# A change to a kernel

A Trainium2 kernel in Tile. Each change is traced through the code before it is run; then its result is given, and at the end why.

## The inputs

From the reference program:

~~~python
D_MODEL = 1024
BATCH = 1
SEQ = 1024
DEPTH = 1
HEAD_DIM = 64
MLA_HEADS = 8
MLA_Q_RANK = 256
MLA_KV_RANK = 128
MLA_NOPE_DIM = 64
MLA_ROPE_DIM = 32
MLA_V_DIM = HEAD_DIM
ROPE_THETA = 10000.0
DIL_HEADS = 8
DIL_PAIRS = ((128, 1), (512, 4), (2048, 16))
DIL_BLOCK = 128
DIL_WIDTH = DIL_HEADS * HEAD_DIM
MLA_WIDTH = MLA_HEADS * MLA_V_DIM
MIX_WIDTH = MLA_WIDTH + DIL_WIDTH
IN_SPLITS = (MLA_Q_RANK, MLA_KV_RANK, MLA_ROPE_DIM, DIL_WIDTH, DIL_WIDTH, DIL_WIDTH)
IN_WIDTH = sum(IN_SPLITS)
D_FF = 2816
CONV_WIDTH = 3
Q_BLOCK = 128
DN_ALPHA = (2.0 * DEPTH) ** 0.25
DN_BETA = (8.0 * DEPTH) ** -0.25
LN_EPS = 1e-5
RMS_EPS = 1e-6
kernel_name = "hybrid_mla_dilated_swa_convffn_deepnorm"
_drawn_inputs = setup_inputs
def setup_inputs(seed: int = 0) -> dict:
    key = jax.random.key(seed)
    ks = jax.random.split(key, 17)
    f32 = jnp.float32
    x = jax.random.normal(ks[0], (BATCH, SEQ, D_MODEL), f32)
    col_scale = jnp.concatenate([jnp.ones((IN_WIDTH - DIL_WIDTH,), f32),
                                 jnp.full((DIL_WIDTH,), DN_BETA, f32)])
    w_in = jax.random.normal(ks[1], (D_MODEL, IN_WIDTH), f32) * D_MODEL ** -0.5 * col_scale
    g_cq = 1.0 + 0.02 * jax.random.normal(ks[2], (MLA_Q_RANK,), f32)
    g_ckv = 1.0 + 0.02 * jax.random.normal(ks[3], (MLA_KV_RANK,), f32)
    w_uq = jax.random.normal(ks[4], (MLA_Q_RANK, MLA_HEADS, MLA_NOPE_DIM + MLA_ROPE_DIM), f32) * MLA_Q_RANK ** -0.5
    w_uk = jax.random.normal(ks[5], (MLA_KV_RANK, MLA_HEADS, MLA_NOPE_DIM), f32) * MLA_KV_RANK ** -0.5
    w_uv = jax.random.normal(ks[6], (MLA_KV_RANK, MLA_HEADS, MLA_V_DIM), f32) * MLA_KV_RANK ** -0.5 * DN_BETA
    w_o = jax.random.normal(ks[7], (MIX_WIDTH, D_MODEL), f32) * MIX_WIDTH ** -0.5 * DN_BETA
    ln1_g = 1.0 + 0.02 * jax.random.normal(ks[8], (D_MODEL,), f32)
    ln1_b = 0.02 * jax.random.normal(ks[9], (D_MODEL,), f32)
    w_up = jax.random.normal(ks[10], (D_MODEL, 2 * D_FF), f32) * D_MODEL ** -0.5 * DN_BETA
    conv_w = jax.random.normal(ks[11], (CONV_WIDTH, 2 * D_FF), f32) * CONV_WIDTH ** -0.5
    conv_b = 0.01 * jax.random.normal(ks[12], (2 * D_FF,), f32)
    w_down = jax.random.normal(ks[13], (D_FF, D_MODEL), f32) * D_FF ** -0.5 * DN_BETA
    ln2_g = 1.0 + 0.02 * jax.random.normal(ks[14], (D_MODEL,), f32)
    ln2_b = 0.02 * jax.random.normal(ks[15], (D_MODEL,), f32)
    return {"x": x, "w_in": w_in, "g_cq": g_cq, "g_ckv": g_ckv, "w_uq": w_uq,
            "w_uk": w_uk, "w_uv": w_uv, "w_o": w_o, "ln1_g": ln1_g, "ln1_b": ln1_b,
            "w_up": w_up, "conv_w": conv_w, "conv_b": conv_b, "w_down": w_down,
            "ln2_g": ln2_g, "ln2_b": ln2_b}
def setup_inputs(seed=0):
    import zlib
    import numpy as np
    out = dict(_drawn_inputs(seed))
    spreads = {}
    factors = {'g_cq': 8.0,
     'g_ckv': 8.0,
     'ln1_g': 8.418,
     'ln1_b': 8.096,
     'conv_b': 27.479,
     'ln2_g': 23.723,
     'ln2_b': 23.681}
    for name, (base, spread) in spreads.items():
        noise = np.random.default_rng([zlib.crc32(name.encode()), seed]).standard_normal(out[name].shape)
        drawn = base * np.exp(spread * noise) if base else spread * noise
        out[name] = __import__('jax').numpy.asarray(drawn.astype(out[name].dtype))
    for name, factor in factors.items():
        out[name] = (out[name] * factor).astype(out[name].dtype)
    return out
~~~

## The kernel

This version passes the check below.

~~~python
import math
from itertools import islice
from contextlib import ExitStack
import numpy as np
import concourse.bass as bass
from concourse import mybir
F32 = mybir.dt.float32
I32 = mybir.dt.int32
F32R = mybir.dt.float32r
AF = mybir.ActivationFunctionType
ALU = mybir.AluOpType
S = 1024
DM = 1024
NT = S // 128
KT = DM // 128
FF = 2816
NF = FF // 128
HEADS = 8
ALPHA = 2.0 ** 0.25
LN_EPS = 1e-5
RMS_EPS = 1e-6
NEG = -1.0e30
def layer_kernel(tc, xT, xn, wqk, wv, wc, gc, wuq, wuk, wuv, wo, lnv, wup, cw, wdn,
                 ident_d, dtab_d, mask_d, cse_d, cso_d, krt_d, out):
    nc = tc.nc
    ctx = ExitStack()
    with ctx:
        ec = ctx.enter_context
        const = ec(tc.tile_pool(name="const", bufs=1))
        k4 = ec(tc.tile_pool(name="k4", bufs=34))
        rot = ec(tc.tile_pool(name="rot", bufs=2))
        small = ec(tc.tile_pool(name="small", bufs=5))
        ps = ec(tc.tile_pool(name="ps", bufs=1, space=bass.MemoryType.PSUM))
        dram = ec(tc.tile_pool(name="dram", bufs=1, space=bass.MemoryType.DRAM))
        def big(name, shape=(128, 1024), dt=F32):
            return k4.tile(list(shape), dt, tag="k4", name=name)
        def raw(name, shape=(128, 1024)):
            return rot.tile(list(shape), F32, tag="raw", bufs=2, name=name)
        region = {}
        def stage(name):
            if region:
                region["cm"].__exit__(None, None, None)
            region["cm"] = tc.tile_pool(name=name, bufs=2)
            region["pool"] = region["cm"].__enter__()
        def rt(name, tag, bufs=2, shape=(128, 1024), dt=F32):
            return region["pool"].tile(list(shape), dt, tag=tag, bufs=bufs, name=name)
        def tt(name):
            return rt(name, "T")
        def wt_tile(name, shape, dt=F32R):
            return rot.tile(list(shape), dt, tag="w", bufs=4, name=name)
        def quart(name, tag, shape=(128, 256)):
            return small.tile(list(shape), F32, tag=tag, bufs=2, name=name)
        def half(name, tag):
            return rt(name, tag, 2, (128, 512), F32R)
        def pS(name):
            return ps.tile([128, 1024], F32, tag="S", bufs=2, name=name)
        def pT(name):
            return ps.tile([128, 512], F32, tag="T", bufs=2, name=name)
        def pO(name):
            return ps.tile([128, 512], F32, tag="O", bufs=1, name=name)
        def pM(name):
            return ps.tile([128, 512], F32, tag="M", bufs=1, name=name)
        def split(hi, lo, src, eng=nc.vector):
            nc.scalar.activation(hi, src, AF.Copy)
            eng.tensor_tensor(lo, src, hi.bitcast(F32), op=ALU.subtract)
        def load_split(name, src, shape, alloc=wt_tile, eng=nc.vector):
            r = raw(name + "_r", shape)
            nc.sync.dma_start(r, src)
            hi = alloc(name + "_h", shape, dt=F32R)
            lo = alloc(name + "_l", shape, dt=F32R)
            split(hi, lo, r, eng)
            return hi, lo
        def mm3(acc, a, b, first, last):
            nc.tensor.matmul(acc, a[0], b[0], start=first, stop=False)
            nc.tensor.matmul(acc, a[0], b[1], start=False, stop=False)
            nc.tensor.matmul(acc, a[1], b[0], start=False, stop=last)
        def rsqrt(out, v, n, eps):
            x = small.tile([128, n], F32, tag="rx", bufs=2, name="rx")
            y = small.tile([128, n], F32, tag="ry", bufs=2, name="ry")
            t = small.tile([128, n], F32, tag="rt", bufs=2, name="rt")
            nc.vector.tensor_scalar(x, v, eps, None, op0=ALU.add)
            yi = y.bitcast(I32)
            nc.vector.tensor_scalar(yi, x.bitcast(I32), 1, None, op0=ALU.logical_shift_right)
            nc.vector.tensor_scalar(yi, yi, -1.0, float(0x5F3759DF), op0=ALU.mult, op1=ALU.add)
            nc.vector.tensor_scalar(x, x, -0.5, None, op0=ALU.mult)
            for i in range(3):
                nc.vector.tensor_tensor(t, y, y, op=ALU.mult)
                nc.vector.tensor_tensor(t, t, x, op=ALU.mult)
                nc.vector.scalar_tensor_tensor(out if i == 2 else y, t, 1.5, y, op0=ALU.add, op1=ALU.mult)
        ident = const.tile([128, 128], F32, name="ident")
        ones = const.tile([128, 128], F32, name="ones")
        gcs = const.tile([128, 3], F32, name="gcs")
        cws = const.tile([128, 2 * NF, 4], F32, name="cws")
        def load_constants():
            nc.sync.dma_start(ident, ident_d)
            nc.gpsimd.memset(ones, 1.0)
            nc.sync.dma_start(gcs, gc)
            nc.sync.dma_start(cws, cw)
        oT = [dram.tile([2, 8, 128, 256], F32, name=f"oT{j}") for j in range(4)]
        x1d = [dram.tile([128, DM], F32, name=f"x1d{t}") for t in range(NT)]
        class Head:
            def __init__(self, pair, par, ops, table, scale, vt, ready):
                self.ready = ready
                self.pair, self.par, self.ops, self.table, self.scale, self.vt = pair, par, ops, table, scale, vt
                self.P, self.T, self.acc = {}, {}, {}
            def scores(self, qb):
                W = (qb + 1) * 128
                sc = pS("sc")
                n = 1 if W <= 512 else 2
                w = W // n
                ops = self.ops()
                for i, (Q, K) in enumerate(ops):
                    for c in range(n):
                        nc.tensor.matmul(sc[:, c * 512:c * 512 + w], Q[:, qb * 128:qb * 128 + 128],
                                         K[:, c * w:c * w + w], start=(i == 0), stop=(i == len(ops) - 1))
                scv = sc.rearrange("p (a b) -> p a b", a=2)[:, :n, :w]
                tv = self.table()[:, 1024 - W:1024].rearrange("p (a b) -> p a b", a=n)
                m = small.tile([128, 1], F32, tag="m", name="m")
                p = rt("p", f"P{qb}", 1, (128, W))
                pv = p.rearrange("p (a b) -> p a b", a=n)
                nc.vector.tensor_tensor_reduce(out=pv, in0=scv, in1=tv, scale=self.scale(qb), scalar=3.0e38,
                                               op0=ALU.add, op1=ALU.min, accum_out=m)
                den = small.tile([128, 1], F32, tag="den", name="den")
                nc.scalar.activation(p, p, AF.Exp, bias=m, scale=-1.0, accum_out=den)
                rden = small.tile([128, 1], F32, tag="rden", name="rden")
                nc.vector.reciprocal(rden, den)
                nc.gpsimd.tensor_scalar(p, p, rden, 1.0, op0=ALU.mult, op1=ALU.mult)
                self.P[qb] = p
                return len(ops) * n * max(0.107, w / 2370.0)
            def turn(self, j, b):
                T = pT("T")
                n, plan = 0, []
                for kb in (2 * b, 2 * b + 1):
                    qs = [q for q in (2 * j, 2 * j + 1) if q >= kb]
                    plan.append((kb, n, 128 * len(qs)))
                    for q in qs:
                        nc.tensor.transpose(T[:, n:n + 128], self.P[q][:, kb * 128:kb * 128 + 128], ident)
                        n += 128
                ph, pl = half("ph", "ph"), half("pl", "pl")
                split(ph[:, :n], pl[:, :n], T[:, :n])
                self.T[j, b] = ph, pl, plan
                return n / 1170.0
            def mix(self, j, b):
                if b == 0:
                    self.acc[j] = pO("acc")
                acc = self.acc[j]
                ph, pl, plan = self.T.pop((j, b))
                cost = 0.0
                for kb, o, w in plan:
                    dst = acc[:, 256 - w:256]
                    nc.tensor.matmul(dst, self.vt(kb), ph[:, o:o + w], start=(kb == 0), stop=False)
                    nc.tensor.matmul(dst, self.vt(kb), pl[:, o:o + w], start=False, stop=(kb == 2 * j + 1))
                    cost += 0.216
                if b == j:
                    o = quart("o", "o")
                    nc.scalar.activation(o, acc[:, :256], AF.Copy)
                    r = slice(64 * self.par, 64 * self.par + 64)
                    for i in range(2):
                        nc.sync.dma_start(oT[j][i, self.pair, r, :], o[64 * i:64 * i + 64, :])
                return cost
        ORDER = (3, 0, 2, 1)
        def pieces(j):
            t = [("turn", b) for b in range(j + 1)]
            x = [("mix", b) for b in range(j + 1)]
            q = [("scores", 0), ("scores", 1)]
            if j == 0:
                return [t[0], q[0], q[1], x[0]]
            r = [t[0], q[0], t[1], x[0], q[1]]
            for b in range(2, j + 1):
                r += [t[b], x[b - 1]]
            return r + [x[j]]
        def run(gen):
            for _ in gen:
                pass
        def chain(*gens):
            for g in gens:
                yield from g
        def attend(heads, fill_of):
            n = len(heads)
            stream = [(i, j) for i in range(n - 2) for j in ORDER]
            stream += [(n - 2, 3), (n - 2, 0), (n - 1, 3), (n - 2, 2), (n - 1, 2), (n - 2, 1), (n - 1, 0), (n - 1, 1)]
            for q in (0, 1):
                heads[0].scores(2 * stream[0][1] + q)
            credit = 0.0
            for k, (i, j) in enumerate(stream):
                h = heads[i]
                if (i < n - 1 and j == 3) or (i, j) == (n - 2, 2):
                    fill, share, whole = fill_of(i, j)
                nxt = stream[k + 1] if k + 1 < len(stream) else None
                ahead = stream[k + 2] if k + 2 < len(stream) else None
                if ahead and ahead[1] == 3 and whole:
                    run(fill)
                for what, b in pieces(j):
                    if what == "scores":
                        if nxt is None:
                            continue
                        while not heads[nxt[0]].ready():
                            credit -= next(fill)
                        credit += share * heads[nxt[0]].scores(2 * nxt[1] + b)
                    elif what == "turn":
                        credit += share * h.turn(j, b)
                    else:
                        credit += share * h.mix(j, b)
                    while credit > 0:
                        c = next(fill, None)
                        if c is None:
                            credit = 0.0
                        elif c == 0.0:
                            break
                        else:
                            credit -= c
            run(fill)
        dq = {}
        def evac_qk(h, g, acc):
            c = slice(g * 512, g * 512 + 512)
            f = rt("stage", "st", 2, (128, 512))
            nc.scalar.activation(f, acc, AF.Copy)
            for i in range(2):
                if g == 0:
                    dq[h, i] = big(f"d{i}", (128, 1024), F32R)
                t = dq[h, i]
                a, b = slice(64 * i, 64 * i + 64), slice(64 - 64 * i, 128 - 64 * i)
                nc.scalar.activation(t[a, c], f[a, :], AF.Copy)
                nc.vector.tensor_tensor(t[b, c], f[a, :], t[a, c].bitcast(F32), op=ALU.subtract)
        def swap_q(h):
            t = dq[h, 0]
            u = big("dqs", (128, 1024), F32R)
            nc.gpsimd.dma_start(u[0:64, :], t[64:128, :])
            nc.gpsimd.dma_start(u[64:128, :], t[0:64, :])
            dq[h, 2] = u
        xh, xl = [], []
        def load_x(kt, parts=1):
            r = raw("x_r")
            h, l = big("xh", dt=F32R), big("xl", dt=F32R)
            n = S // parts
            for i in range(parts):
                s = slice(i * n, i * n + n)
                nc.sync.dma_start(r[:, s], xT[kt * 128:kt * 128 + 128, s])
                split(h[:, s], l[:, s], r[:, s])
            xh.append(h)
            xl.append(l)
        def x3(kt, s):
            return xh[kt][:, s], xl[kt][:, s]
        def load_slab(i):
            return load_split("wqk", wqk[i], (128, KT, 128))
        def w3(wt, kt):
            return wt[0][:, kt, :], wt[1][:, kt, :]
        def in_qk(h, pacc):
            wt = load_slab(h)
            for g in range(2):
                acc = pacc("acc_qk")
                for kt in range(KT):
                    mm3(acc, w3(wt, kt), x3(kt, slice(g * 512, g * 512 + 512)), kt == 0, kt == KT - 1)
                    if kt % 2:
                        yield 1.3
                evac_qk(h, g, acc)
            swap_q(h)
        vf, vd = [], {}
        def split_v(pr):
            vd[pr] = [big("vd", (128, 4, 2, 128), F32R) for _ in range(2)]
            for i in range(2):
                f = vf[pr][:, 4 * i:4 * i + 4, :].rearrange("p t (h e) -> p t h e", h=2)
                split(vd[pr][i][:, :, :, 0:64], vd[pr][i][:, :, :, 64:128], f)
        def all_banks(name):
            s0, s1, t0, t1, o, m = pS(name), pS(name), pT(name), pT(name), pO(name), pM(name)
            return [t0, t1, m, o, s0[:, :512], s0[:, 512:], s1[:, :512], s1[:, 512:]]
        stage("att")
        vf += [big("vf", (128, NT, 128)) for _ in range(4)]
        accs = all_banks("acc_v")
        for kt in range(KT):
            if kt == 0:
                r, wt = raw("wv_r", (128, 2, 512)), (wt_tile("wv_h", (128, 2, 512)), wt_tile("wv_l", (128, 2, 512)))
                nc.sync.dma_start(r[:, 0], wv[0][:, 0])
                split(wt[0][:, 0], wt[1][:, 0], r[:, 0])
                load_x(0, 4)
                nc.sync.dma_start(r[:, 1], wv[0][:, 1])
                split(wt[0][:, 1], wt[1][:, 1], r[:, 1])
            else:
                if kt % 2 == 0:
                    wt = load_split("wv", wv[kt // 2], (128, 2, 512))
                load_x(kt)
            if kt == 2:
                load_constants()
            for t in range(NT):
                mm3(accs[t], x3(kt, slice(t * 128, t * 128 + 128)), w3(wt, kt % 2), kt == 0, kt == KT - 1)
        for t in range(NT):
            for pr in range(4):
                a, o = accs[t][:, pr * 128:pr * 128 + 128], vf[pr][:, t, :]
                if pr % 2:
                    nc.vector.tensor_copy(o, a)
                else:
                    nc.scalar.activation(o, a, AF.Copy)
        cT, cf = {}, {}
        KE, KO = {}, {}
        rs = const.tile([128, 8], F32, name="rs")
        rq = const.tile([128, 8], F32, name="rq")
        def in_c():
            ms = const.tile([128, 3, 8], F32, name="ms")
            for i in (2, 3, 0, 1):
                wt = load_split("wc", wc[i], (128, KT, 128))
                cf[i] = big("cf")
                if i == 3:
                    krt = tt("krt")
                    nc.sync.dma_start(krt, krt_d)
                for g in range(2):
                    s = slice(g * 512, g * 512 + 512)
                    acc = pT("acc_c")
                    for kt in range(KT):
                        mm3(acc, w3(wt, kt), x3(kt, s), kt == 0, kt == KT - 1)
                    f = rt("stage", "st", 2, (128, 512))
                    if i == 3:
                        nc.vector.tensor_tensor(f[0:64], acc[0:64], krt[0:64, s], op=ALU.mult)
                        nc.vector.tensor_tensor(acc[64:128], acc[64:128], krt[64:128, s], op=ALU.mult)
                        nc.vector.tensor_tensor(cf[i][0:64, s], acc[64:128], f[0:64], op=ALU.add)
                        nc.vector.tensor_tensor(cf[i][64:128, s], acc[64:128], f[0:64], op=ALU.add)
                        continue
                    nc.scalar.activation(cf[i][:, s], acc, AF.Copy, scale=gcs[:, i:i + 1])
                    nc.scalar.activation(f, acc, AF.Square)
                    T = pM("Tms")
                    for q in range(4):
                        nc.tensor.matmul(T[:, q:q + 1], f[:, q * 128:q * 128 + 128], ones[:, 0:1],
                                         start=True, stop=True)
                    nc.vector.tensor_copy(ms[:, i, 4 * g:4 * g + 4], T[:, 0:4])
                mv = small.tile([128, 8], F32, tag="mvc", bufs=1, name="mvc")
                if i == 1:
                    nc.vector.tensor_tensor(mv, ms[:, 0, :], ms[:, 1, :], op=ALU.add)
                    nc.vector.tensor_scalar(mv, mv, 1.0 / 256.0, None, op0=ALU.mult)
                    rsqrt(rq, mv, 8, RMS_EPS)
                    nc.vector.tensor_scalar(rq, rq, -1.0 / math.sqrt(96.0), None, op0=ALU.mult)
                if i == 2:
                    nc.vector.tensor_scalar(mv, ms[:, 2, :], 1.0 / 128.0, None, op0=ALU.mult)
                    rsqrt(rs, mv, 8, RMS_EPS)
            for g in range(2):
                s = slice(g * 512, g * 512 + 512)
                dg = rt("dg", "st", 2, (128, 4, 128))
                T = pO("Tbc")
                for q in range(4):
                    nc.gpsimd.tensor_scalar(dg[:, q], ident, rs[:, 4 * g + q:4 * g + q + 1], 1.0,
                                            op0=ALU.mult, op1=ALU.mult)
                    nc.tensor.matmul(T[:, q * 128:q * 128 + 128], ones, dg[:, q], start=True, stop=True)
                nc.vector.tensor_tensor(cf[2][:, s], cf[2][:, s], T, op=ALU.mult)
        in_c()
        split_v(0)
        run(in_qk(0, pT))
        L = {}
        def mla_prepare():
            L["mask"] = big("mask")
            nc.sync.dma_start(L["mask"], mask_d)
            for i, d in enumerate((cse_d, cso_d)):
                L["cs", i] = big("cs")
                nc.sync.dma_start(L["cs", i], d)
            L["uq"] = [load_split("uq", wuq[i], (128, 1024), big) for i in range(2)]
            uv = load_split("uv", wuv, (128, 512), big)
            L["uk"] = load_split("uk", wuk, (128, 512), big)
            for i in (2, 0, 1):
                cT[i] = (big("cTh", dt=F32R), big("cTl", dt=F32R))
                split(cT[i][0], cT[i][1], cf[i])
                yield 0.8
            for i in range(2):
                KE[i], KO[i] = big("KE", dt=F32R), big("KO", dt=F32R)
            for K, r in ((KE, slice(64, 128)), (KO, slice(0, 64))):
                split(K[0][r], K[1][r], cf[3][r])
                yield 0.8
            ckv = cT[2]
            vm = [[big("vm", (128, 2, 4, 128), F32R) for _ in range(4)] for _ in range(2)]
            L["v"] = vm
            for t in range(NT):
                acc = pM("acc_vm")
                s = slice(t * 128, t * 128 + 128)
                mm3(acc, (ckv[0][:, s], ckv[1][:, s]), (uv[0], uv[1]), True, True)
                f = rt("stage", "st", 2, (128, 512))
                nc.scalar.activation(f, acc, AF.Copy)
                acc = f
                for i in range(2):
                    a = acc[:, i * 256:i * 256 + 256].rearrange("p (h e) -> p h e", h=4)
                    o = vm[i][t // 2][:, t % 2]
                    split(o[:, :, 0:64], o[:, :, 64:128], a)
                yield 0.65
        def mla_qk(h):
            uk, uq, ckv = L["uk"], L["uq"], cT[2]
            c = slice((h // 2) * 128, (h // 2) * 128 + 128)
            for g in range(2):
                s = slice(g * 512, g * 512 + 512)
                acc = pM("acc_k")
                mm3(acc, (uk[0][:, c], uk[1][:, c]), (ckv[0][:, s], ckv[1][:, s]), True, True)
                K, r = (KO, slice(64, 128)) if h % 2 else (KE, slice(0, 64))
                split(K[0][r, s], K[1][r, s], acc[r, :])
                yield 0.65
            c = slice(h * 128, h * 128 + 128)
            qh, ql = big("qh", dt=F32R), big("ql", dt=F32R)
            L["q", h] = qh, ql
            qf = tt("qf")
            for g in range(2):
                s = slice(g * 512, g * 512 + 512)
                acc = pM("acc_q")
                for b in range(2):
                    mm3(acc, (uq[b][0][:, c], uq[b][1][:, c]), (cT[b][0][:, s], cT[b][1][:, s]), b == 0, b == 1)
                nc.vector.tensor_tensor(qf[:, s], acc, L["cs", h % 2][:, s], op=ALU.mult)
                nc.scalar.activation(qh[:, s], qf[:, s], AF.Copy)
                nc.gpsimd.tensor_tensor(ql[:, s], qf[:, s], qh[:, s].bitcast(F32), op=ALU.subtract)
                yield 1.3
            L["done", h] = True
        tabs = {}
        def load_tab(h):
            tabs[h] = tt("tab")
            nc.sync.dma_start(tabs[h], dtab_d[h])
        def dil_head(h):
            return Head(4 + h // 2, h % 2,
                        lambda: [(dq[h, 0], dq[h, 1]), (dq[h, 2], dq[h, 1])], lambda: tabs[h],
                        lambda qb: -0.125, lambda kb: vd[h // 2][kb // 4][:, kb % 4, h % 2, :],
                        lambda: (h, 2) in dq and h // 2 in vd)
        def mla_head(h):
            K = KO if h % 2 else KE
            return Head(h // 2, h % 2,
                        lambda: [(L["q", h][0], K[0]), (L["q", h][0], K[1]), (L["q", h][1], K[0])],
                        lambda: L["mask"], lambda qb: rq[:, qb:qb + 1],
                        lambda kb: L["v"][h // 4][kb // 2][:, kb % 2, h % 4, :],
                        lambda: ("done", h) in L)
        wos = []
        def load_wo(n):
            while n and len(wos) < 8:
                wos.append(load_split("wo", wo[len(wos)], (128, 1024), big, nc.gpsimd))
                n -= 1
        def lead_in():
            for h in range(1, 8):
                if h % 2 == 0:
                    split_v(h // 2)
                    yield 0.8
                yield from in_qk(h, pM)
            yield from mla_prepare()
            yield from mla_qk(0)
        lead = lead_in()
        def fill_of(i, j):
            if i < 8:
                if i + 1 < 8:
                    load_tab(i + 1)
                return lead, 1.1, i == 7
            h = i - 8
            if j == 2:
                return early(), 1.2, False
            if h >= 4:
                load_wo((2, 2, 4)[h - 4])
            return mla_qk(h + 1), 0.4, True
        def load_ln(i):
            r = []
            for k in range(2):
                t = big("lnv")
                nc.sync.dma_start(t, lnv[2 * i + k:2 * i + k + 1, :].to_broadcast([128, DM]))
                r.append(t)
            return r
        def layer_norm(hx, gb, parts=1, dst=None):
            st = small.tile([128, 2, 6], F32, tag="st", name="st")
            for c in range(2):
                nc.vector.bn_stats(st[:, c, :], hx[:, c * 512:c * 512 + 512])
            mv = small.tile([128, 2], F32, tag="mv", name="mv")
            nc.vector.bn_aggr(mv, st)
            rs = small.tile([128, 1], F32, tag="rs1", name="rs1")
            rsqrt(rs, mv[:, 1:2], 1, LN_EPS)
            for a in range(0, DM, DM // parts):
                c = slice(a, a + DM // parts)
                nc.vector.scalar_tensor_tensor(hx[:, c], hx[:, c], mv[:, 0:1], gb[0][:, c],
                                               op0=ALU.subtract, op1=ALU.mult)
            for a in range(0, DM, DM // parts):
                c = slice(a, a + DM // parts)
                nc.vector.scalar_tensor_tensor(hx[:, c], hx[:, c], rs, gb[1][:, c], op0=ALU.mult, op1=ALU.add)
                if dst is not None:
                    nc.sync.dma_start(dst[:, c], hx[:, c])
        def load_o(t):
            hs = []
            for i in range(2):
                hs.append(raw("ot", (128, 8, 128)))
                nc.sync.dma_start(hs[i], oT[t // 2][i, :, :, (t % 2) * 128:(t % 2) * 128 + 128]
                                  .rearrange("r p t -> p r t"))
            nc.gpsimd.tensor_tensor(hs[0], hs[0], hs[1], op=ALU.add)
            oh, ol = wt_tile("oh", (128, 8, 128)), wt_tile("ol", (128, 8, 128))
            split(oh, ol, hs[0])
            return oh, ol
        def project(acc, o, c):
            s = slice(c * 512, c * 512 + 512)
            for pr in range(8):
                mm3(acc, (o[0][:, pr, :], o[1][:, pr, :]), (wos[pr][0][:, s], wos[pr][1][:, s]), pr == 0, pr == 7)
                if pr % 2:
                    yield 1.3
        def residual1(hx, xr, acc, c):
            s = slice(c * 512, c * 512 + 512)
            nc.vector.scalar_tensor_tensor(hx[:, s], xr[:, s], ALPHA, acc, op0=ALU.mult, op1=ALU.add)
        first = []
        def early():
            load_wo(8)
            for t in (6, 7):
                o = load_o(t)
                hx = big("hx")
                nc.sync.dma_start(hx, xn[t * 128:t * 128 + 128, :])
                first.append((t, hx))
                yield 0.0
                for c in range(2):
                    acc = pM("acc_o")
                    yield from project(acc, o, c)
                    residual1(hx, hx, acc, c)
        load_tab(0)
        attend([dil_head(h) for h in range(8)] + [mla_head(h) for h in range(8)], fill_of)
        stage("ffn")
        ln1 = load_ln(0)
        x1T = [[(big("x1h", (128, 2, 512), F32R), big("x1l", (128, 2, 512), F32R)) for _ in range(4)]
               for _ in range(2)]
        def turn_x1(t, hx):
            layer_norm(hx, ln1, 1, x1d[t])
            g, tq = t // 4, t % 4
            for c in range(2):
                T = pT("Tx")
                for i in range(4):
                    nc.tensor.transpose(T[:, i * 128:i * 128 + 128],
                                        hx[:, (4 * c + i) * 128:(4 * c + i) * 128 + 128], ident)
                for kp in range(2):
                    h, l = x1T[g][2 * c + kp]
                    src = T[:, kp * 256:kp * 256 + 256].rearrange("p (a b) -> p a b", a=2)
                    split(h[:, :, tq * 128:tq * 128 + 128], l[:, :, tq * 128:tq * 128 + 128], src)
        for a in first:
            turn_x1(*a)
        for t in (4, 5, 0, 1, 2, 3):
            o = load_o(t)
            xr = rt("xr", "A", 4)
            nc.sync.dma_start(xr, xn[t * 128:t * 128 + 128, :])
            acc = pS("acc_o")
            hx = rt("hx", "y", 3)
            for c in range(2):
                run(project(acc[:, c * 512:c * 512 + 512], o, c))
            for c in range(2):
                residual1(hx, xr, acc[:, c * 512:c * 512 + 512], c)
            turn_x1(t, hx)
        act = []
        def up(i):
            wt = load_split("wup", wup[i], (128, KT, 128))
            acc = pS("acc_u")
            for g in (1, 0):
                for kt in range(KT):
                    h, l = x1T[g][kt // 2]
                    mm3(acc[:, g * 512:g * 512 + 512], w3(wt, kt), (h[:, kt % 2, :], l[:, kt % 2, :]),
                        kt == 0, kt == KT - 1)
            y = rt("y", "y", 3)
            nc.scalar.activation(y, acc, AF.Identity, scale=cws[:, i, 2:3], bias=cws[:, i, 3:4])
            nc.vector.scalar_tensor_tensor(y[:, 1:], acc[:, :S - 1], cws[:, i, 1:2], y[:, 1:],
                                           op0=ALU.mult, op1=ALU.add)
            nc.vector.scalar_tensor_tensor(y[:, 2:], acc[:, :S - 2], cws[:, i, 0:1], y[:, 2:],
                                           op0=ALU.mult, op1=ALU.add)
            return y
        for f in range(NF):
            ya = up(2 * f)
            yg = up(2 * f + 1)
            nc.scalar.activation(yg, yg, AF.Gelu_apprx_tanh)
            a = big("act") if f < 18 else rt("act", "A", 4)
            nc.vector.tensor_tensor(a, ya, yg, op=ALU.mult)
            act.append(a)
        ln2 = load_ln(1)
        TAIL = 4
        def residual(t, acc):
            xr = rt("x1r", "y", 3)
            nc.sync.dma_start(xr, x1d[t])
            hx = big("h2")
            for c in range(2):
                s = slice(c * 512, c * 512 + 512)
                nc.vector.scalar_tensor_tensor(hx[:, s], xr[:, s], ALPHA, acc[c], op0=ALU.mult, op1=ALU.add)
            return hx
        def finish(t, hx):
            layer_norm(hx, ln2, 2 if t == NT - 1 else 1, out[t * 128:t * 128 + 128, :])
        pending = []
        for g in range(2):
            banks = all_banks("acc_d")
            accs = [banks[2 * i:2 * i + 2] for i in range(4)]
            def down(f, tq, wt, ah, al, cs=(0, 1)):
                s = slice(tq * 128, tq * 128 + 128)
                for c in cs:
                    d = slice(c * 512, c * 512 + 512)
                    mm3(accs[tq][c], (ah[:, s], al[:, s]), (wt[0][:, d], wt[1][:, d]), f == 0, f == NF - 1)
            held = []
            for f in range(NF):
                tail = g == 1 and f >= NF - TAIL
                wt = load_split("wdn", wdn[f], (128, 1024), big if tail else wt_tile)
                if tail:
                    hl = big("ahl", (128, 2, 512), F32R)
                    ah, al = hl[:, 0, :], hl[:, 1, :]
                else:
                    ah, al = half("ah", "ph"), half("al", "pl")
                split(ah, al, act[f][:, g * 512:g * 512 + 512])
                if tail:
                    held.append((f, wt, ah, al))
                else:
                    for tq in range(4):
                        down(f, tq, wt, ah, al)
                if g == 1 and f % 4 == 2 and pending:
                    finish(*pending.pop(0))
            for tq in range(4):
                for cs in ((0,), (1,)) if tq == 3 else ((0, 1),):
                    for f, wt, ah, al in held:
                        down(f, tq, wt, ah, al, cs)
                hx = residual(4 * g + tq, accs[tq])
                if g == 0:
                    pending.append((tq, hx))
                else:
                    finish(4 + tq, hx)
        region["cm"].__exit__(None, None, None)
def _constants():
    f = np.float32
    ident = np.eye(128, dtype=f)
    d = (np.arange(128)[:, None] + 896 - np.arange(1024)[None, :]).astype(np.float64)
    c = (((d >= 0) & (d <= 128)).astype(np.float64) + ((d >= 0) & (d <= 512) & (d % 4 == 0))
         + ((d >= 0) & (d % 16 == 0)))
    lnc = np.log(np.where(c > 0, c, 1.0))
    dtab = np.stack([np.where(c > 0, 8.0 * (lnc - 2.0 ** -(h + 1) * d), NEG) for h in range(8)]).astype(f)
    mask = np.where(d >= 0, 0.0, NEG).astype(f)
    freqs = (10000.0 ** (-(np.arange(16) / 16.0))).astype(f)
    ang = (np.arange(S, dtype=f)[:, None] * freqs[None, :]).astype(np.float64)
    cos, sin = np.cos(ang).astype(f), np.sin(ang).astype(f)
    n = np.concatenate([cos, cos, -sin, sin], axis=1)
    krt = np.concatenate([cos.T] * 4 + [-sin.T, sin.T] * 2, axis=0)
    one = np.ones((64, S), f)
    cse = np.concatenate([one, n.T], axis=0)
    cso = np.concatenate([n.T, one], axis=0)
    return ident, dtab, mask, np.ascontiguousarray(cse), np.ascontiguousarray(cso), krt
def _lay_out(x, w_in, g_cq, g_ckv, w_uq, w_uk, w_uv, w_o, ln1_g, ln1_b, w_up, conv_w, conv_b, w_down,
             ln2_g, ln2_b):
    A = lambda a: np.ascontiguousarray(np.asarray(a))
    x, w_in, w_uq = A(x)[0], A(w_in), A(w_uq)
    def slab(w):
        return w.reshape(KT, 128, w.shape[1]).transpose(1, 0, 2)
    qk = []
    for h in range(8):
        c = 64 * h
        qk.append(slab(np.concatenate([w_in[:, 416 + c:480 + c], w_in[:, 928 + c:992 + c]], axis=1)))
    wv = w_in[:, 1440:1952].reshape(4, 2, 128, 512).transpose(0, 2, 1, 3)
    kr, ks = w_in[:, 384:416], np.concatenate([w_in[:, 400:416], w_in[:, 384:400]], axis=1)
    wc = np.stack([slab(w) for w in (w_in[:, :128], w_in[:, 128:256], w_in[:, 256:384],
                                     np.concatenate([kr, kr, ks, ks], axis=1))])
    gc = np.concatenate([A(g_cq), A(g_ckv)]).reshape(3, 128).T
    uq = []
    for h in range(8):
        w = w_uq[:, h]
        rope = np.concatenate([w[:, 64:96], w[:, 80:96], w[:, 64:80]], axis=1)
        uq.append(np.concatenate([w[:, :64], rope] if h % 2 == 0 else [rope, w[:, :64]], axis=1))
    wuq = np.concatenate(uq, axis=1).reshape(2, 128, 1024)
    lnv = np.stack([A(ln1_g), A(ln1_b), A(ln2_g), A(ln2_b)])
    w_up = A(w_up)
    wup, cwl = [], []
    cwb = np.concatenate([A(conv_w), A(conv_b)[None]], axis=0)
    for f in range(NF):
        for b in (0, FF):
            c = slice(b + 128 * f, b + 128 * f + 128)
            wup.append(slab(w_up[:, c]))
            cwl.append(cwb[:, c].T)
    cw = np.stack(cwl, axis=1)
    ident, dtab, mask, cse, cso, krt = _constants()
    return [x.T, x, np.stack(qk), wv, wc, gc, wuq, A(w_uk).reshape(128, 512), A(w_uv).reshape(128, 512),
            A(w_o).reshape(8, 128, 1024), lnv, np.stack(wup), cw, A(w_down).reshape(NF, 128, 1024),
            ident, dtab, mask, cse, cso, krt]
_NAMES = ["xT", "xn", "wqk", "wv", "wc", "gc", "wuq", "wuk", "wuv", "wo", "lnv", "wup", "cw", "wdn",
          "ident", "dtab", "mask", "cse", "cso", "krt"]
def kernel(**inputs):
    import concourse.bacc as _bacc
    import concourse.tile as _tile
    from concourse.bass_utils import run_bass_kernel_spmd as _run
    nc = _bacc.Bacc("TRN2", target_bir_lowering=False, num_devices=1)
    arrays, args = {}, []
    for name, a in zip(_NAMES, _lay_out(**inputs)):
        a = np.ascontiguousarray(a)
        arrays[f"in_{name}"] = a
        args.append(nc.dram_tensor(f"in_{name}", a.shape, mybir.dt.from_np(a.dtype), kind="ExternalInput").ap())
    args.append(nc.dram_tensor("out_0", (1, S, DM), F32, kind="ExternalOutput").ap())
    with _tile.TileContext(nc, schedule_with_timeline_sim=True) as tc:
        layer_kernel(tc, *args[:-1], args[-1].rearrange("b s d -> (b s) d"))
    r = _run(nc, [arrays], core_ids=[0])
    return r.results[0]["out_0"]
~~~

## The check

Each version is built for the chip and then run in the instruction-level simulator with its race detector on. The run must end, and the outputs must be finite and agree with the reference within bounds. A version can fail by a data race, a semaphore race, a deadlock, NaN or inf, wrong values, a read of memory that it has not written, or a refusal by the build. The simulator fills memory that was never written with NaN and refuses most reads of bytes that still belong to an earlier tile. Tile gives a tile its slot at its first write; tiles of one tag take their slots in the order in which the code first writes them, while other ready work may be reordered; a deadlock over slots is found when the kernel is built.

## Change 1, to the kernel above

~~~diff
--- before.py
+++ after.py
@@ -20,6 +20,7 @@
 LN_EPS = 1e-5
 RMS_EPS = 1e-6
 NEG = -1.0e30
+ND = 6
 def layer_kernel(tc, xT, xn, wqk, wv, wc, gc, wuq, wuk, wuv, wo, lnv, wup, cw, wdn,
                  ident_d, dtab_d, mask_d, cse_d, cso_d, krt_d, out):
     nc = tc.nc
@@ -27,13 +28,16 @@
     with ctx:
         ec = ctx.enter_context
         const = ec(tc.tile_pool(name="const", bufs=1))
-        k4 = ec(tc.tile_pool(name="k4", bufs=34))
+        k4 = ec(tc.tile_pool(name="k4", bufs=34 - ND))
+        kd = ec(tc.tile_pool(name="kd", bufs=ND))
         rot = ec(tc.tile_pool(name="rot", bufs=2))
         small = ec(tc.tile_pool(name="small", bufs=5))
         ps = ec(tc.tile_pool(name="ps", bufs=1, space=bass.MemoryType.PSUM))
         dram = ec(tc.tile_pool(name="dram", bufs=1, space=bass.MemoryType.DRAM))
         def big(name, shape=(128, 1024), dt=F32):
             return k4.tile(list(shape), dt, tag="k4", name=name)
+        def bigd(name, shape=(128, 1024), dt=F32):
+            return kd.tile(list(shape), dt, tag="kd", name=name)
         def raw(name, shape=(128, 1024)):
             return rot.tile(list(shape), F32, tag="raw", bufs=2, name=name)
         region = {}
@@ -70,6 +74,12 @@
             lo = alloc(name + "_l", shape, dt=F32R)
             split(hi, lo, r, eng)
             return hi, lo
+        def load_pair(name, src):
+            r = raw(name + "_r", (128, 512))
+            nc.sync.dma_start(r, src)
+            t = big(name, (128, 2, 512), F32R)
+            split(t[:, 0], t[:, 1], r, nc.gpsimd)
+            return t[:, 0], t[:, 1]
         def mm3(acc, a, b, first, last):
             nc.tensor.matmul(acc, a[0], b[0], start=first, stop=False)
             nc.tensor.matmul(acc, a[0], b[1], start=False, stop=False)
@@ -217,14 +227,14 @@
             nc.scalar.activation(f, acc, AF.Copy)
             for i in range(2):
                 if g == 0:
-                    dq[h, i] = big(f"d{i}", (128, 1024), F32R)
+                    dq[h, i] = bigd(f"d{i}", (128, 1024), F32R)
                 t = dq[h, i]
                 a, b = slice(64 * i, 64 * i + 64), slice(64 - 64 * i, 128 - 64 * i)
                 nc.scalar.activation(t[a, c], f[a, :], AF.Copy)
                 nc.vector.tensor_tensor(t[b, c], f[a, :], t[a, c].bitcast(F32), op=ALU.subtract)
         def swap_q(h):
             t = dq[h, 0]
-            u = big("dqs", (128, 1024), F32R)
+            u = bigd("dqs", (128, 1024), F32R)
             nc.gpsimd.dma_start(u[0:64, :], t[64:128, :])
             nc.gpsimd.dma_start(u[64:128, :], t[0:64, :])
             dq[h, 2] = u
@@ -349,17 +359,17 @@
             for i, d in enumerate((cse_d, cso_d)):
                 L["cs", i] = big("cs")
                 nc.sync.dma_start(L["cs", i], d)
-            L["uq"] = [load_split("uq", wuq[i], (128, 1024), big) for i in range(2)]
-            uv = load_split("uv", wuv, (128, 512), big)
-            L["uk"] = load_split("uk", wuk, (128, 512), big)
+            L["uq"] = [load_split("uq", wuq[i], (128, 1024), big, nc.gpsimd) for i in range(2)]
+            uv = load_pair("uv", wuv)
+            L["uk"] = load_pair("uk", wuk)
             for i in (2, 0, 1):
                 cT[i] = (big("cTh", dt=F32R), big("cTl", dt=F32R))
-                split(cT[i][0], cT[i][1], cf[i])
+                split(cT[i][0], cT[i][1], cf[i], nc.gpsimd)
                 yield 0.8
             for i in range(2):
                 KE[i], KO[i] = big("KE", dt=F32R), big("KO", dt=F32R)
             for K, r in ((KE, slice(64, 128)), (KO, slice(0, 64))):
-                split(K[0][r], K[1][r], cf[3][r])
+                split(K[0][r], K[1][r], cf[3][r], nc.gpsimd)
                 yield 0.8
             ckv = cT[2]
             vm = [[big("vm", (128, 2, 4, 128), F32R) for _ in range(4)] for _ in range(2)]
@@ -387,7 +397,7 @@
                 split(K[0][r, s], K[1][r, s], acc[r, :])
                 yield 0.65
             c = slice(h * 128, h * 128 + 128)
-            qh, ql = big("qh", dt=F32R), big("ql", dt=F32R)
+            qh, ql = bigd("qh", dt=F32R), bigd("ql", dt=F32R)
             L["q", h] = qh, ql
             qf = tt("qf")
             for g in range(2):
@@ -419,7 +429,7 @@
         wos = []
         def load_wo(n):
             while n and len(wos) < 8:
-                wos.append(load_split("wo", wo[len(wos)], (128, 1024), big, nc.gpsimd))
+                wos.append(load_split("wo", wo[len(wos)], (128, 1024), bigd if len(wos) < ND // 2 else big, nc.gpsimd))
                 n -= 1
         def lead_in():
             for h in range(1, 8):
@@ -548,7 +558,7 @@
             ya = up(2 * f)
             yg = up(2 * f + 1)
             nc.scalar.activation(yg, yg, AF.Gelu_apprx_tanh)
-            a = big("act") if f < 18 else rt("act", "A", 4)
+            a = bigd("act") if f < ND else big("act") if f < 18 else rt("act", "A", 4)
             nc.vector.tensor_tensor(a, ya, yg, op=ALU.mult)
             act.append(a)
         ln2 = load_ln(1)
~~~

### Trace

1. The hunks, in order.
- `ND = 6` is a new constant.
- Pool `k4` drops from 34 to 28 slots, and a new pool `kd` has 6 slots. A slot is 4 KiB per partition, so the SBUF total stays at 34 slots.
- `bigd` allocates from `kd` under tag `kd`.
- `load_pair` loads into a `raw` tile and puts hi and lo in one `k4` tile of shape (128, 2, 512); the subtract runs on GpSimd.
- `evac_qk`: `dq[h,0]` and `dq[h,1]` move to `kd`.
- `swap_q`: `dq[h,2]` moves to `kd`.
- `mla_prepare`: `uv` and `uk` take one `k4` slot each in place of two; the subtracts for `uq`, `cT`, `KE`, `KO` move to GpSimd.
- `mla_qk`: `qh`, `ql` move to `kd`.
- `load_wo`: `wos[0..2]`, six tiles, move to `kd`.
- FFN: `act[0..5]` move to `kd`.

2. Are the new GpSimd operands legal? The Trainium skill, "PSUM — Partial Sum Buffer", states that GpSimd has no access to PSUM. The inputs are `r` from `raw`, `cf[i]`, `cf[3][r]` and the hi tiles, all in SBUF, with inputs and output on the same partitions. The PSUM split `split(K[0][r, s], K[1][r, s], acc[r, :])` keeps the default `nc.vector`. In `load_pair`, `split` writes `t[:, 0]` and then `t[:, 1]`, 512 columns each, before `mm3` reads them, and `uk[0][:, c]` reaches at most column 512. Nothing illegal or unwritten here.

3. Do 28 slots of `k4` carry the opening? `vf` 4, `xh`/`xl` 16, `cf` 4 and `vd[0]` 2 make 26. `vf[0]` is released after `split_v(0)`. `split_v(1)` brings 25 + 2 = 27, then 26 once `vf[1]` goes. `vd[0]` is released after head 1, which needs nothing from `k4`. The later pairs repeat this pattern. It fits.

4. `kd` in the dilated heads: three tiles per head, so head h+2 needs the slots of head h, which are released by the last `scores` of head h. Does the fill write head h+2 while head h still has scores to issue?
Head 0 by hand, `share` 1.1, `fill_of(0, 3)` returns `lead`. Costs: `scores` gives qb0 0.214, qb1 0.216, qb2 0.324, qb3 0.432, qb4 0.540, qb5 0.648, qb6 0.756, qb7 0.864. `turn` gives 0.4376 for 512 columns and 0.328 for 384; `mix` gives 0.432.
- (0,3): turns 1.641, mixes 1.728, scores of (0,0) 0.43: 3.80.
- (0,0): 0.328 + 0.432 + scores qb4, qb5 1.188: 1.95.
- (0,2): 1.203 + 1.296 + scores qb2, qb3 0.756: 3.26.
- (0,1): 0.766 + 0.864 + scores of (1,3) 1.62: 3.25.

The sum is 12.25, or 13.5 of credit per head. `in_qk` costs 8 × 1.3 = 10.4, plus 0.8 on even heads. Credit outruns cost, so the fill can gain on the heads.

5. Follow the gain. The last scores of head h are issued inside (h,2); up to its end the credit is 9.0 × 1.1 = 9.9.
Head 0: 9.9 draws 8 yields (10.4), credit −0.5. In (0,1), `turn(1,0)` adds 0.48, leaving −0.02. `while not heads[nxt[0]].ready(): credit -= next(fill)` then runs `evac_qk(1,1)`, `swap_q(1)`, `split_v(1)` and costs 0.8. Head 0 ends with 13.5 earned: 11.2 plus two yields of `in_qk(2)`, 13.8 spent.
The first `kd` write of `in_qk(h)` is `evac_qk(h, 0, acc)`, run by the fifth `next` of that generator, after four yields.
Head 1 starts at credit −0.3 with two yields of `in_qk(2)` done; it needs the slots of head 0, which are free. Six yields remain, 7.8, passed at about 8.1 earned. The following `next` finishes head 2 and enters `in_qk(3)` for one yield, 9.1. By 9.9 earned one more yield comes, 10.4. That is two yields of `in_qk(3)` at the end of (1,2), so `evac_qk(3,0)` comes after head 1's scores. Head 1 ends with 13.2 available: 7.8 + 5 × 1.3 = 14.3 spent, five yields of `in_qk(3)`, credit −1.1.

6. Head 2 starts at −1.1. Three yields of `in_qk(3)` remain (3.9), then `split_v(2)` 0.8, then four yields of `in_qk(4)` 5.2: 9.9 in all. The fifth `next` fires when earned credit passes 9.9 + 1.1 = 11.0. The last scores of head 2, qb3, come in (2,2), whose pieces are t0, q0, t1, x0, q1: earned by then (3.80 + 1.95 + 0.438 + 0.324 + 0.438 + 0.432 + 0.432) × 1.1 = 8.6. So `evac_qk(4,0)` still follows them. In totals: through head 2, earned 40.4; spent to four yields of `in_qk(4)` is 10.4 + 0.8 + 10.4 + 10.4 + 0.8 + 5.2 = 38.0, then 39.3, then 40.6: six yields done.

7. Head 3. `evac_qk(5,0)` fires once the earned total passes 38.0 + 5.2 + 5.2 = 48.4. Head 3 starts at 40.4, so the mark is 8.0 into the head, or 7.27 before the share. In (3,2) the running sum starts at 5.75: t0 6.19, q0 6.51, t1 6.95, x0 7.38. At x0 the credit passes the mark (40.43 + 8.12 = 48.55), so `evac_qk(5,0)` is traced before q1, which is `scores(3)` of head 3.
At that point `kd` holds `dq[3,0..2]` and `dq[4,0..2]`: all six slots. `dq[5,0]` and `dq[5,1]` must wait until head 3's `scores(3)` matmuls are done, and those are traced later.

8. Is that a cycle? `scores(3)` of head 3 needs a `pS` slot, `P3` (its last reader was `turn(1, ·)` of head 2) and `dq[3]`; none of them depends on `dq[5]`. Tile may reorder ready work, so the matmuls can go first. The tags whose write order is fixed need checking. `f` (tag `st`) is written before the wait and held. `pM`: `acc_qk` for g = 1 needs only `nc.scalar.activation(f, acc, AF.Copy)`, which runs. No cycle at head 3.

9. The lead grows by about 2.7 a head. `evac_qk(6,0)` fires past 48.4 + 5.2 + 0.8 + 5.2 = 59.6, 5.7 into head 4 (start 53.9). It waits for all scores of head 4, and `evac_qk(6,1)` takes the second `st` slot. Those scores use tags `S`, `P`, `m`, `den`, `rden`, and the turns and mixes use PSUM `T`, `O`, `ph`, `pl`, `o`. None uses `st`, `M`, `w` or `raw`, so they can proceed and release `dq[4]`. `load_tab` (tag `T` of the region) is independent of them too. Heads 6 and 7 close the same way.

10. `mla_prepare` is then traced from about 75.2, during head 5. Its `k4` demand: mask 1, cs 2, uq 4, uv 1, uk 1, cT 6, K 4, vm 8 = 27. `x` is released after `in_qk(7)`; `cf` goes as it is split. `vd[3]` was written earlier and holds 2: 27 + 2 = 29 exceeds 28, so the last `vm` tile waits for `vd[3]` or `uv`. `vm[0][3]`, `vm[1][3]` are written at t = 6. `uv` is read until t = 7, whose `mm3` needs `pM` (freed by the copy to `f`) and can run while t = 6 waits; `uv` is released, and 28 suffice. In any case heads 6 and 7 need nothing from `k4` and release `vd[3]`.

11. MLA heads: two `kd` tiles a head, three heads fit. `load_wo` at h = 4 writes `wos[0]`, `wos[1]`, four `kd` tiles held until the projection, and is traced before `mla_qk(5)`. `q4` holds 2 slots, `wos` takes 4; `q5` waits until head 4's scores end, which is possible. At h = 5, `load_wo(2)` writes `wos[2]` into `kd` once `q5` is released: `wos[0..2]` now hold all six slots. `mla_qk(6)` is traced next: `qh, ql = bigd(...)` come later in the tag's order and need a slot. `wos` is last read by `project`, which reads `oT`, which needs `mix` of MLA heads 6 and 7, which needs `q6`. The cycle is closed on every schedule.

12. FFN: `act[0..5]` would follow `wos[0..2]` in `kd` without conflict; 12 `act`, 16 `x1T` and 2 `ln1` make 30 against 28 in `k4`, a second slot shortage, since `x1T` lives until the last `up`. It lies later.

13. The slot cycle of step 11 is certain and comes first; step 12 gives the same kind. The build should report a deadlock over slots.

Verdict before the run: it deadlocks (chance of passing: 2 in 100).

### Result

The version deadlocked.

~~~text
DeadlockException: Deadlock detected!
Tile qh_5089 (needed by I-5100, InstActivation from kernel.py::409) is waiting for a slot of tag 'kd' of pool 'kd' (bufs=6); all of that tag's slots are held by wo_h_4694, wo_h_4700, wo_h_4995, wo_l_4695, wo_l_4701, wo_l_4996.
If the tiles on a line above must be live at the same time, raise bufs= for their tag or give some of them another tag.
  line 678, in kernel: with _tile.TileContext(nc, schedule_with_timeline_sim=True) as tc:
~~~

## Trying a fix

Step 11 found this fault: the six holders in the message are the hi and lo tiles of `wos[0..2]`, filling `kd` (bufs=6), and `qh_5089` is the `qh` of `mla_qk(6)`. Weights may enter `kd` only behind the last `qh`, `ql`, so the last three suit.

~~~diff
--- before.py
+++ after.py
@@ -430,5 +430,5 @@
         def load_wo(n):
             while n and len(wos) < 8:
-                wos.append(load_split("wo", wo[len(wos)], (128, 1024), bigd if len(wos) < ND // 2 else big, nc.gpsimd))
+                wos.append(load_split("wo", wo[len(wos)], (128, 1024), bigd if len(wos) >= 8 - ND // 2 else big, nc.gpsimd))
                 n -= 1
         def lead_in():
@@ -450,5 +450,5 @@
                 return early(), 1.2, False
             if h >= 4:
-                load_wo((2, 2, 4)[h - 4])
+                load_wo((2, 2, 1)[h - 4])
             return mla_qk(h + 1), 0.4, True
         def load_ln(i):
~~~

`early` now loads `wos[5..7]` after `mla_qk(7)` is traced, so they wait only for finished scores, which need no `wos`. `k4` is tight: 10 `wos`, 2 `ln1` and 16 `x1T` fill 28 slots; later 16 `x1T` and 12 `act` do, `ln1` being dead by then, contrary to step 12. The late weights hold up only `project`. A hidden order or race remains possible, but passing is likely. Chance of passing: 80 in 100.

The patched version passed the check.

The pass confirms that the cycle over `kd` is gone and that the patched version has no other slot deadlock; no chip ran it. The patch cures the fault: it puts `wos[0..2]` back in `k4`, gives their places in `kd` to `wos[5..7]`, which it loads later, and keeps the other moves to `kd`. "only behind the last `qh`" is too strict: two weight tiles earlier would leave four slots. "hold up only `project`" is false: `load_o` waits too, its `raw` tiles following theirs. No hunk was tested alone.

## Why change 1 failed

The deciding rule is the stated Tile rule: tiles of one tag are first written in code order, and a slot returns only after its tile's last reader.

Before the change the queries and the weights shared the 34 slots of `k4`. There `qf` is computed whole without `qh`, so the last `mla_qk` could release `uq`, `uk` and `cT` while its `qh` still waited for a slot. In `kd` nothing but queries and weights could return one.

On a chip. The build stops while the instructions are being ordered, so no program exists and nothing reaches a chip.

The trace in hindsight. Step 11 decided it.

Step 12 is false: "12 `act`, 16 `x1T` and 2 `ln1` make 30 against 28". `ln1` is last read in the final `turn_x1`, before any `up`, so the count is 12 + 16 = 28, which fits. The patched version keeps these lines. Step 13's clause "step 12 gives the same kind" is false for the same reason.

Step 9's "Heads 6 and 7 close the same way" was asserted without a count. The patched version, whose dilated-head and `mla_prepare` lines are unchanged, settles steps 8 to 10 as free of cycles.

To carry over. When a shared pool is split into a small tag, list in code order the long-lived tiles placed in it, and check that each later tile on which their last reader depends still finds a free slot.
